# A change to a kernel

A Trainium2 kernel in raw Bass. Each change is traced through the code before it is run; then its result is given, and at the end why.

## The inputs

From the reference program:

~~~python
D_MODEL = 1024
BATCH = 1
SEQ = 256
DEPTH = 2
N_HEADS = 16
HEAD_DIM = D_MODEL // N_HEADS
D_FF = ((8 * D_MODEL // 3 + 127) // 128) * 128
CONV_WIDTH = 3
Q_BLOCK = 128
N_MIXERS = 2
N_MOD = 6
RMS_EPS = 1e-6
N_SB_LAYERS = (DEPTH + 1) // 2
N_FOX_LAYERS = DEPTH // 2
GRID_W = 64
CTX_LEN = 256
N_MIXERS_2 = 4
NORM_EPS = 1e-6
ROPE_THETA = 10000.0
HEAD_DIM_2 = 64
BLOCK = 128
NEG_INF = -1e30
DIFF_HEADS = D_MODEL // (2 * HEAD_DIM_2)
DIFF_V_DIM = 2 * HEAD_DIM_2
DIFF_QK_WIDTH = 2 * DIFF_HEADS * HEAD_DIM_2
DIFF_V_WIDTH = DIFF_HEADS * DIFF_V_DIM
SHORT_CONV_W = 3
WIN_Q_HEADS = D_MODEL // HEAD_DIM_2
WIN_KV_HEADS = 4
WIN_GROUP = WIN_Q_HEADS // WIN_KV_HEADS
WINDOW = 128
SPAN = BLOCK + 2 * WINDOW
CONF_CONV_W = 31
D_FF_2 = -(-(8 * D_MODEL) // (3 * 256)) * 256
_drawn_inputs = setup_inputs
def setup_inputs(seed=0):
    out = dict(first_inputs(seed))
    for name, value in second_inputs(seed + 1).items():
        if name != "x":
            out[name + "_2"] = value
    return out
def setup_inputs(seed=0):
    import zlib
    import numpy as np
    out = dict(_drawn_inputs(seed))
    spreads = {}
    factors = {'g_ffn_post': 2.685,
     'b_conv': 6.979,
     'norm2_2': 3.083,
     'diff_q_norm_2': 8.0,
     'diff_k_norm_2': 8.0,
     'diff_lam_q1_2': 64.0,
     'diff_lam_k1_2': 64.0,
     'diff_lam_q2_2': 8.0,
     'diff_lam_k2_2': 8.0,
     'diff_subln_2': 5.291}
    for name, (base, spread) in spreads.items():
        noise = np.random.default_rng([zlib.crc32(name.encode()), seed]).standard_normal(out[name].shape)
        drawn = base * np.exp(spread * noise) if base else spread * noise
        out[name] = jnp.asarray(drawn.astype(out[name].dtype))
    for name, factor in factors.items():
        out[name] = (out[name] * factor).astype(out[name].dtype)
    return out
~~~

## The kernel

This version passes the check below. Parts that the changes do not touch are left out, as marked.

~~~python
import numpy as np
from contextlib import ExitStack
import concourse.bass as bass
from concourse import mybir
D, S, FF, H, P = 1024, 256, 2816, 16, 128
KT, FT = D // P, FF // P
EPS = 1e-6
NRAW, NSPL = 4, 6
LAYERS = 4
LAM_INIT = 0.8 - 0.6 * float(np.exp(-0.3 * 0))
NEG = -1e30
SM = {}
def _layout():
    at = 0
    for name, n in [(f"g{l}{k}", 8) for l in range(4) for k in "af"] + \
            [(f"gp{l}{k}", 8) for l in range(2) for k in "af"] + \
            [(f"b{l}{p}", 8) for l in range(4) for p in range(6)] + \
            [(f"wc{l}{k}", FT) for l in range(2) for k in range(3)] + [(f"bc{l}", FT) for l in range(2)] + \
            [(f"sc{k}", 8) for k in range(3)] + [("bf", 1)]:
        SM[name] = (at, n)
        at += n
    return at
NSM = _layout()
CHUNKS = []
HALF = {}
def _chunk(array, index, *keys):
    CHUNKS.append((array, index, [len(HALF) + i for i in range(len(keys))]))
    for key in keys:
        HALF[key] = len(HALF)
def _order():
    start = {}
    for l in range(LAYERS):
# ... lines 33 to 56 left out
        start["ffn", l] = len(HALF)
# ... lines 58 to 64 left out
START = _order()
NH = len(HALF)
CHUNK_OF = {n: (c, n - halves[0]) for c, (_, _, halves) in enumerate(CHUNKS) for n in halves}
# ... lines 68 to 70 left out
LO_AHEAD = {0: START["mix", 0] + 14, 1: START["mix", 1] + 15}
HEAD_STEPS = (17, H + 4)
HEADS_AFTER = {}
for _l in range(2):
    for _i in range(16):
        if _i >= 4:
            HEADS_AFTER[LO_AHEAD[_l] + _i] = [(_l, _i - 4)]
    HEADS_AFTER[LO_AHEAD[_l] + 15] += [(_l, s) for s in range(12, HEAD_STEPS[_l])]
UNITS = [2 if g % 3 == 0 else 4 for g in range(6)]
UNIT_LIST = [(g, t) for g in range(6) for t in range(UNITS[g])]
SLOTS = len(UNIT_LIST) + 10
for _u in range(SLOTS):
    _done = sum(1 for u in range(min(_u + 1, len(UNIT_LIST))) if UNIT_LIST[u][1] == UNITS[UNIT_LIST[u][0]] - 1)
    _late = min(max(_u - 24, 0), 4)
    HEADS_AFTER.setdefault(START["mix", 2] + 5 + 4 * _done + _late, []).append((2, _u))
MODS_AT = {}
def _spread(groups, places, first=0, end=None):
    steps = [(l, p, j) for l, p in groups for j in range(8)][first:end]
    for i, step in enumerate(steps):
        MODS_AT.setdefault(places[i * len(places) // len(steps)], []).append(step)
def _plan():
    def heads(l, first, last):
        return [("head", l, s) for s in range(first, last)]
    def halves(first, last):
        return [("lo", n) for n in range(first, last)]
    _spread([(0, 2), (0, 3)], [("head", 0, s + d) for s in range(0, 12, 2) for d in (0, 1, 1)])
    _spread([(0, 4)], heads(0, 13, 17))
# ... lines 98 to 104 stand in the diff
    _spread([(2, 5), (3, 1), (3, 0)], halves(START["ffn", 2] + 6, START["ffn", 2] + 44), 0, 20)
    _spread([(3, 0), (3, 2), (3, 3)], halves(START["ffn", 2] + 44, START["ffn", 2] + 62), 4, 24)
    _spread([(3, 4)], halves(START["mix", 3] + 6, START["ffn", 3] - 4))
    _spread([(3, 5)], halves(START["ffn", 3] + 8, START["ffn", 3] + 44))
_plan()
def _order_of_steps():
    steps = list(STEPS_FIRST)
    for n in range(NH):
        steps += MODS_AT.get(("lo", n), [])
        for place in HEADS_AFTER.get(n, []):
            steps += MODS_AT.get(("head", *place), [])
    return steps
STEP_AT, FIN_AT = {}, {}
def _mod_counts():
    for l, p, j in _order_of_steps():
        for c in rows_of(l, p):
            STEP_AT[l, p, j, c] = len(STEP_AT) + 1
            if (l, p) in ((0, 0), (0, 1)):
                if p == 0 and j % 2:
                    FIN_AT[0, 1, j // 2] = 3 * (j // 2) + 3
            elif j == 7:
                before = max(FIN_AT.values())
                FIN_AT[l, p, c] = before + (2 if p in (1, 4) or (p in (2, 5) and l < 2) else 1)
_mod_counts()
GATES = [(l, p) for l in range(LAYERS) for p in (2, 5)]
GATE_OUT, GATE_IN = {}, {}
def _gate_loads():
    for gate, after, then in (
            ((0, 2), ("wo", 0, 6), ("gate", 0, 0, 0)), ((0, 5), ("down", 0, 14), ("down", 0, 18)),
            ((1, 2), ("q", 1, 3, 0), ("k", 1, 3, 0)), ((1, 5), ("gate", 1, 7, 0), ("gate", 1, 9, 0)),
            ((2, 2), ("d", 4, 0, 0), ("d", 5, 0, 0)), ((2, 5), ("down", 2, 14), ("down", 2, 18)),
            ((3, 2), ("c", 2, 0), ("c", 3, 0)), ((3, 5), ("down", 3, 16), ("down", 3, 20))):
# ... lines 137 to 158 left out
def build(nc, A, out):
# ... lines 160 to 162 left out
    with stack:
# ... lines 164 to 184 left out
        sm = sb("sm", [P, NSM])
# ... lines 186 to 198 left out
        mat = stack.enter_context(nc.psum_tensor("mat", [P, 8, 512], f32))
# ... lines 200 to 205 left out
        s_half, s_prod, s_tile, s_tr, s_trc, s_gate_row = (sem(n) for n in (
            "s_half", "s_prod", "s_tile", "s_tr", "s_trc", "s_gate_row"))
# ... lines 208 to 210 left out
        s_step, s_mod, s_take, s_gate_out, s_gate_in = (sem(n) for n in (
            "s_step", "s_mod", "s_take", "s_gate_out", "s_gate_in"))
# ... lines 213 to 228 left out
        s_gate, s_gconv, s_silu, s_mul, s_ah, s_al = (sem(n) for n in (
            "s_gate", "s_gconv", "s_silu", "s_mul", "s_ah", "s_al"))
        s_glow, s_gsum, s_ulow, s_usum = (sem(n) for n in ("s_glow", "s_gsum", "s_ulow", "s_usum"))
# ... lines 232 to 236 left out
        v01 = att[:, 4096:6144].rearrange("p (t d) -> p t d", t=2)
        kT2 = att[:, 2048:6144].rearrange("p (k t) -> p k t", k=8)
        v2 = att[:, 6144:10240].rearrange("p (t d) -> p t d", t=4)
        cx = begin[:, 11264:13312].rearrange("p (t d) -> p t d", t=2)
        zs = [att[:, 6144 + 384 * i:6144 + 384 * i + 384] for i in range(4)]
        ws = [att[:, 6144 + 384 * i:6144 + 384 * i + 384] for i in range(4, 10)]
        def forget_w(h):
            return ws[h % 3]
        def forget_mask(h):
            return ws[3 + h % 3]
        def forget_sums_of(four):
            if four < 2:
                return xn[:, four, :]
            return tmp[:, 4 * four - 8:4 * four - 6, :].rearrange("p a b -> p (a b)")
        def forget_sums(h):
            return forget_sums_of(h // 4)[:, 256 * (h % 4):256 * (h % 4) + 256]
        tab_rope, tab_qkg, tab_lam = xn[:, 0, 0:512], xn[:, 0, 512:768], xn[:, 0, 768:1024]
        tab_prod = xn[:, 1, 0:128]
        first_row = tmp[0:1, 0:2, :].rearrange("p a b -> p (a b)")
        start_loads = [begin[:, 2048 * i:2048 * i + 2048] for i in (0, 1, 2, 4, 5, 6)]
        pads = att[:, 0:1032].rearrange("p (b i t) -> p b i t", b=2, i=2)
        one_row = ones[0:H, 0:1].to_broadcast([H, S])
        pe, act, dve, pool, sp = nc.tensor, nc.scalar, nc.vector, nc.gpsimd, nc.sync
        def bank(b):
            return mat[:, b, :]
# ... lines 262 to 268 stand in the diff
        def parted_count(l, j):
            return 11 * (l - PARTED[0]) + j
        def high_part(b):
            return mat[:, b:b + 2, 0:256]
        def low_part(b):
            return mat[:, b:b + 2, 256:512]
        def row_bank(l, p):
            return bank(4) if l in PARTED and p == 5 else bank(6)
        CTX_BANK = (5, 7, 4, 6)
        MOD_ROW = [6 * (b // 2) + 3 * (b % 2) for b in range(8)]
        MOD_AT = [0] + [max(FIN_AT[b // 2, 3 * (b % 2) + i, rows_of(b // 2, 3 * (b % 2) + i)[0]] for i in range(2))
                        for b in range(1, 8)]
        CTX_ROW, CTX_AT = 24, max(FIN_AT[2, 0, 2], FIN_AT[2, 1, 2])
        def post_stat(b, t, c):
            return st[:, 8 * (b % 6) + 2 * t + c:8 * (b % 6) + 2 * t + c + 1]
        def norm_sum(b, t, c):
            return st[:, 8 * (b % 6) + 4 + 2 * t + c:8 * (b % 6) + 4 + 2 * t + c + 1]
        def pair_by(b, t, p):
            if b in BY_TILE:
                return "both" if (t, p) == (0, 0) else "act" if t == 0 or p < 2 else "dve"
            if t == 0:
                return "act" if p < 2 else "dve"
            return "both" if p < 2 else "act"
        def pair_bank(b, t, p, copy=0):
            if b in BY_TILE:
                if t == 0:
                    return ((4, 6)[copy], 0) if p == 0 else (5, 0) if p == 1 else (7, 256 * (p - 2))
                return (4, 256 * p) if p < 2 else (6, 256 * (p - 2))
            if t == 0:
                return (4, 256 * p) if p < 2 else (7, 256 * (p - 2))
            return (2 * p + copy, 0) if p < 2 else (7, 256 * (p - 2))
        PAIRS = [(0, p) for p in range(4)] + [(1, p) for p in range(4)]
        SQ, POW, ROW, PROD = {}, {}, {}, {}
        TMA, TMD, HH, HL, TR = {}, {}, {}, {}, {}
        sums = 0
        for b in range(9):
# ... lines 305 to 404 left out
        def sync_program():
            sp.dma_start(first_row, A["crow"][0:1, :]).then_inc(s_cin[0], 16)
            for f, item in enumerate(FETCHES):
# ... lines 408 to 429 left out
                if item in GATE_OUT:
                    gate = GATES.index(GATE_OUT[item])
                    sp.wait_ge(s_take, gate + 1)
                    sp.dma_start(A["gates"][gate:gate + 1, :].rearrange("o (k p) -> (o k) p", p=P), grow[:, :]
                                 ).then_inc(s_gate_out, 16)
                if item in GATE_IN:
                    l, p = GATE_IN[item]
                    gate = GATES.index((l, p))
# ... lines 438 to 445 left out
                if f == 1:
                    sp.dma_start(sm[:, :], A["smalls"]).then_inc(s_small, 16)
# ... lines 448 to 475 left out
        def gate_row(l, p):
            pe.wait_ge(s_mod, FIN_AT[l, p, rows_of(l, p)[0]])
            pe.transpose(row_bank(l, p)[0:8, 0:P], modc[:, 6 * l + p, :], ident[:, :]).then_inc(s_gate_row, 1)
# ... lines 479 to 551 left out
        def token_parts(halves, nk, order, sH, sL, ready, then=None):
            for k, t, *half in order:
                n = halves[k]
# ... lines 555 to 558 left out
                    ready(k, t)
                wh, wl = split_weights(n)
                left, low = sH[:, k, P * t:P * t + P], sL[:, k, P * t:P * t + P]
                for c in chunks:
                    pe.matmul(bank(2 * t + c), left, wh[:, 512 * c:512 * c + 512], start=(k == 0), stop=False)
                for c in chunks:
                    pe.matmul(bank(2 * t + c), left, wl[:, 512 * c:512 * c + 512], start=False, stop=False)
                for c in chunks:
                    m = pe.matmul(bank(2 * t + c), low, wh[:, 512 * c:512 * c + 512], start=False,
                                  stop=(k == nk - 1))
                if t == 1 and chunks[-1] == 1:
                    m.then_inc(s_half, 1)
                elif k == nk - 1:
                    m.then_inc(s_prod, 1)
                if then and (k, t) in then:
                    then[k, t]()
                yield k, t
        def transposes(b, t, first, last, copy=0):
            for p in range(first, last + 1):
                pe.wait_ge(s_row, ROW[b, f"xn{t}{p // 2}"])
                o, at = pair_bank(b, t, p, copy)
                for j in range(2):
                    m = pe.transpose(bank(o)[:, at + P * j:at + P * j + P], xn[:, t, (2 * p + j) * P:(2 * p + j + 1) * P],
                                     ident[:, :])
            m.then_inc(s_tr, 1)
        def tensor_boundary(b):
            transposes(b, 0, 0, 1)
            transposes(b, 0, 2, 3)
            if b == 3:
                gate_row(1, 5)
            if b == 6:
                gate_row(3, 2)
            for p in range(2):
                for copy in range(2):
                    transposes(b, 1, p, p, copy)
            pe.wait_ge(s_tmd, TMD[b, 0, 3])
            transposes(b, 1, 2, 3)
        def by_tile_begin(b):
            transposes(b, 0, 0, 0, 0)
            transposes(b, 0, 0, 0, 1)
            transposes(b, 0, 1, 1)
        def by_tile_second(b):
            pe.wait_ge(s_hh, HH[b, 0, 0])
            transposes(b, 1, 0, 1)
            pe.wait_ge(s_tmd, TMD[b, 0, 0])
            transposes(b, 1, 2, 3)
        def start_tile(k):
            return bank(4 + k // 2)[:, 256 * (k % 2):256 * (k % 2) + 256]
        def tensor_program():
            pe.wait_ge(s_mem, 1)
            pe.wait_ge(s_cin[0], 16)
            for i in range(2):
                m = pe.matmul(bank(i), ones[0:1, :], first_row[:, 512 * i:512 * i + 512], start=True, stop=True)
            m.then_inc(s_crow0, 1)
            pe.wait_ge(s_const, 1)
            for t in range(2):
                if t == 0:
# ... lines 616 to 619 left out
                    m = pe.transpose(start_tile(k)[:, P * t:P * t + P], xn[:, t, P * k:P * k + P], ident[:, :])
                m.then_inc(s_tr, 1)
            for l in range(LAYERS):
                def o_ready(k, t):
                    if t == 0 and l < 2:
                        pe.wait_ge(s_ol, 8 * l + k + 1)
                    elif t == 0 and k % 2 == 0:
                        pe.wait_ge(s_ol, 16 + 4 * (l - 2) + k // 2 + 1)
                    if k == 0 and l == 0:
                        pe.wait_ge(s_w, 16 if t else 10)
                    if (k, t) == (0, 0) and l == 1:
                        pe.wait_ge(s_max, 24)
                        pe.wait_ge(s_w, H + 9)
                    if k == 0 and l == 2:
                        pe.wait_ge(s_ol, 16 + 2)
                    if k == 0 and l == 3:
                        pe.wait_ge(s_row, ROW[6, "b11"])
                order = token_order(KT, [1, 1, 1, 1] if l == 2 else [1, 1, 2])
                if l == 0:
                    order = [(k, 0) for k in range(6)] + [(k, 1) for k in range(4)] + \
                        [(k, 0, c) for c in range(2) for k in (6, 7)] + [(k, 1, c) for c in range(2) for k in range(4, 8)]
                elif l == 1:
                    order = [(k, t) for k in range(4) for t in range(2)] + [(4, 0), (5, 0)] + \
                        [(k, 0, c) for c in range(2) for k in (6, 7)] + [(k, 1, c) for c in range(2) for k in range(4, 8)]
                wo = token_parts(range(HALF["wo", l, 0], HALF["wo", l, 0] + KT), KT, order, oH, oL, o_ready)
                if l < 2:
                    tensor_causal(l, wo)
                elif l == 2:
                    tensor_differential(wo)
                else:
                    tensor_short_conv()
                for _ in wo:
                    pass
                tensor_boundary(2 * l + 1)
                for j in range(11):
                    if l in PARTED:
                        if j >= 2:
                            pe.wait_ge(s_usum, parted_count(l, j - 2) + 1)
                        if j == 0:
                            parted_boundary(HALF["gate", l, j, 0], parted_bank(j, 0), 2 * l + 1)
                        else:
                            parted_product(HALF["gate", l, j, 0], parted_bank(j, 0))
                        if j > 0:
                            pe.wait_ge(s_gsum, parted_count(l, j - 1) + 1)
                        parted_product(HALF["up", l, j, 0], parted_bank(j, 1))
                        continue
                    if j > 0:
                        pe.wait_ge(s_gconv, 2 * (11 * l + j))
                    if j == 0:
                        boundary_product(HALF["gate", l, j, 0], 4, 2 * l + 1)
                    else:
                        feature_product(HALF["gate", l, j, 0], 4)
                    if j > 0:
                        pe.wait_ge(s_mul, 11 * l + j)
                    feature_product(HALF["up", l, j, 0], 7)
                def a_ready(k, t):
                    if t == 0 and k % 2 == 0:
                        pe.wait_ge(s_al, 11 * l + k // 2 + 1)
                    if k == 0:
                        pe.wait_ge(s_row, ROW[2 * l + 1, "b11"])
                    if k == 0 and l in PARTED:
                        pe.wait_ge(s_gsum if t else s_usum, parted_count(l, 10 if t else 9) + 1)
                if l != 1:
                    gate_row(l, 5)
                token_product(range(HALF["down", l, 0], HALF["down", l, 0] + FT), FT, token_order(FT, [1] * 9 + [2], 1 if l < 2 else 2), aH, aL, a_ready)
# ... lines 685 to 704 left out
        def tensor_causal(l, wo):
# ... lines 706 to 725 left out
            if l == 1:
                feature_product(HALF["fg",], 7, tiles=1)
                gate_row(1, 2)
# ... lines 729 to 792 left out
        def tensor_stick_breaking(step):
            pair = step // 2
            if step % 2 == 0:
# ... lines 796 to 798 left out
                if pair == 4:
                    gate_row(0, 2)
# ... lines 801 to 852 left out
        def tensor_differential(wo):
            parts = {20: 1, 21: 1, 22: 1, 23: 1, 24: 1, 25: 2, 26: 1, 27: 2, 28: 2}
            for u in range(SLOTS):
# ... lines 856 to 859 left out
                if u == 1:
                    gate_row(2, 2)
# ... lines 862 to 904 left out
        def tensor_ctx():
            for i in range(4):
                t, g = i // 2, i % 2
                pe.wait_ge(s_crow, t + 1)
                if i == 3:
                    pe.wait_ge(s_take, GATES.index((2, 2)) + 1)
# ... lines 911 to 987 left out
        def hi(count=1):
            for n in range(done_hi[0], min(done_hi[0] + count, NH)):
                c, h = CHUNK_OF[n]
                f = FETCH_OF["w", c]
                act.wait_ge(s_raw[f % NRAW], 16 * (f // NRAW + 1))
                if n >= NSPL:
                    act.wait_ge(s_half, n - NSPL + 1)
                act.activation(whi[:, n % NSPL, :], raw[:, f % NRAW, 1024 * h:1024 * h + 1024], ACT.Copy).then_inc(s_hi, 1)
            done_hi[0] = min(done_hi[0] + count, NH)
        def gate_taken(l, p):
            gate = GATES.index((l, p))
            act.wait_ge(s_gate_row, gate + 1)
            if gate:
                act.wait_ge(s_gate_out, 16 * gate)
            act.activation(grow[:, :], row_bank(l, p)[0:8, 0:P], ACT.Copy).then_inc(s_take, 1)
        def scalar_pair(b, t, *pairs):
            for p in pairs:
# ... lines 1005 to 1008 left out
                for j in range(2):
                    kt, row = 2 * p + j, MOD_ROW[b]
                    y = hH[:, kt, P * t:P * t + P] if both else tmp[:, 2 * t + p // 2, 256 * (p % 2) + P * j:][:, 0:P]
                    m = act.activation(y, bank(o)[:, at + P * j:at + P * j + P], ACT.Identity,
                                       bias=modc[:, row, kt:kt + 1], scale=modc[:, row + 1, kt:kt + 1])
# ... lines 1014 to 1023 left out
        def wait_product(engine, b, t, c):
            if t == 1 and (c == 1 or b in BY_TILE):
                engine.wait_ge(s_half, START["ffn", (b - 1) // 2] if b % 2 else START["mix", b // 2])
            else:
                engine.wait_ge(s_prod, PROD[b, t, c])
        def scalar_square(b, kind, t, c):
# ... lines 1030 to 1040 left out
            if c == 0:
                act.activation(at, at, ACT.Identity, bias=epsc[:, :], scale=1.0 / D).then_inc(s_pow, 1)
# ... lines 1043 to 1047 left out
            act.activation(at, at, ACT.Ln, bias=ahead, scale=1.0 / D).then_inc(s_pow, 1)
            act.wait_ge(s_pow, POW[b, kind, t, 1] - 1)
            act.activation(at, at, ACT.Exp, scale=-0.5).then_inc(s_pow, 1)
        def scalar_boundary(b, early=0):
            low = b <= 4
            if low:
                scalar_square(b, "o", 0, 0)
                hi(early)
                scalar_square(b, "o", 0, 1)
                hi(early)
            scalar_square(b, "x", 0, 0)
            scalar_square(b, "x", 0, 1)
            if low:
                scalar_square(b, "o", 1, 0)
                scalar_square(b, "o", 1, 1)
                scalar_pair(b, 0, 0)
                scalar_square(b, "x", 1, 0)
            else:
                scalar_square(b, "x", 1, 0)
                scalar_pair(b, 0, 0)
            scalar_square(b, "x", 1, 1)
            scalar_pair(b, 0, 1)
            scalar_high(b, 0, 0, 1, 2)
            scalar_pair(b, 1, 0, 1)
            scalar_high(b, 0, 3)
            for p in (2, 3):
                scalar_pair(b, 1, p)
                scalar_high(b, 1, p)
            if b == 3:
                gate_taken(1, 5)
            if b == 6:
                gate_taken(3, 2)
            hi(4)
        def scalar_by_tile(b):
            scalar_square(b, "o", 0, 0)
            scalar_square(b, "o", 0, 1)
            hi(1)
            scalar_square(b, "x", 0, 0)
            scalar_square(b, "x", 0, 1)
            hi(1)
            scalar_pair(b, 0, 0)
            scalar_square(b, "o", 1, 1)
            scalar_pair(b, 0, 1)
            scalar_high(b, 0, 1)
            if b == 2:
                hi(1)
            scalar_pair(b, 0, 2)
            scalar_high(b, 0, 2)
            if b == 2:
                scalar_square(b, "x", 1, 0)
                scalar_square(b, "x", 1, 1)
                hi(1)
            scalar_pair(b, 0, 3)
            scalar_high(b, 0, 3)
            if b == 4:
                scalar_square(b, "x", 1, 0)
                scalar_square(b, "x", 1, 1)
                hi(1)
# ... lines 1106 to 1109 left out
            if b == 4:
                hi(1)
        def start_rows(k):
            return tmp[:, k // 2, 256 * (k % 2):256 * (k % 2) + 256]
        def scalar_program():
# ... lines 1115 to 1120 left out
            act.activation(xn[:, 1, :], x[:, 1, :], ACT.Identity, scale=norm_sum(0, 1, 1)).then_inc(s_xn1, 1)
            hi(1)
            act.wait_ge(s_tr, 2)
            for q in range(4):
# ... lines 1125 to 1127 left out
                for k in (2 * q, 2 * q + 1):
                    act.activation(start_rows(k), start_rows(k) if q == 3 else start_tile(k), ACT.Identity,
                                   bias=modc[:, 0, k:k + 1], scale=modc[:, 1, k:k + 1]).then_inc(s_tma, 1)
# ... lines 1131 to 1133 left out
                if q == 0:
                    hi(1)
                    act.activation(tmp[:, 3, :], bank(7), ACT.Copy).then_inc(s_spare, 1)
                if q < 3:
                    hi(3)
                    if q == 2:
                        hi(1)
            for l in range(LAYERS):
# ... lines 1142 to 1147 left out
                if l in (0, 3):
                    hi(2 if l == 0 else 4)
# ... lines 1150 to 1153 left out
                if l != 1:
                    gate_taken(l, 5)
                if l == 1:
                    hi(6)
# ... lines 1158 to 1163 left out
                    hi(12)
                else:
                    hi(18)
# ... lines 1167 to 1170 left out
        def scalar_causal(l):
            if l == 1:
                hi(6)
            else:
                hi(2)
                act.wait_ge(s_half, HALF["qk", 3] + 1)
                for n, dst in enumerate((qT, kT)):
                    act.activation(dst[:, 0:2, :], two(bank((4, 7)[n])), ACT.Copy, scale=(0.125 if n == 0 else 1.0)
                                   ).then_inc(s_qk, 1)
                hi(2)
            for t in range(2):
# ... lines 1182 to 1186 left out
                hi(1)
            if l == 0:
                act.preload_act_table_set("natural_log_exp_and_others")
            else:
                hi(1)
                gate_taken(1, 2)
                y = tmp[0:H, 2, 256:512]
                act.wait_ge(s_fg, 2)
                act.activation(y, y, ACT.Exp, scale=-1.0).then_inc(s_fga, 1)
                act.wait_ge(s_fga, 1)
                act.activation(y, y, ACT.Ln, bias=1.0).then_inc(s_fga, 1)
            step = scalar_stick_breaking if l == 0 else scalar_forgetting
            at = 0
            for j in range(1 - l, 4):
                if l == 0 and j == 3:
                    act.wait_ge(s_lamv, 1)
                    act.activation(lamc[:, 0:2], lamc[:, 0:2], ACT.Exp).then_inc(s_lame, 1)
                for n, dst in enumerate((qT, kT)):
                    hi(1)
                    if j > 0:
                        step(at)
                    act.wait_ge(s_half, HALF["qk"[n], l, j, 1] + 1)
                    act.activation(dst[:, 2 * j:2 * j + 2, :], two(bank(4 if n == 0 else 7)), ACT.Copy,
                                   scale=(0.125 if n == 0 else 1.0)).then_inc(s_qk, 1)
                    hi(1)
                    if j > 0:
                        step(at + 1)
                        at += 2
            if l == 0:
                scalar_stick_last()
            while l == 1 and at < H + 4:
                step(at)
                if at >= 16:
                    hi(1)
                at += 1
        def out_tile(h):
            return tmp[:, 6 if h // 2 % 2 else 3, 0:256]
        def scalar_out(l, h):
            if h % 2 == 0:
                return
            act.wait_ge(s_val, H * l + h + 1)
            if h >= 5:
                act.wait_ge(s_ol, 8 * l + h // 2 - 1)
            act.activation(out_tile(h), mat[:, 5, 0:256], ACT.Copy).then_inc(s_o, 1)
            act.wait_ge(s_o, 8 * l + h // 2 + 1)
            act.activation(oH[:, h // 2, :], out_tile(h), ACT.Copy).then_inc(s_oh, 1)
        def stick_logs(pair):
            for h in (2 * pair, 2 * pair + 1):
                act.wait_ge(s_min, h + 1)
                act.activation(stick_w(h), stick_w(h), ACT.Exp).then_inc(s_log, 1)
            for i, h in enumerate((2 * pair, 2 * pair + 1)):
                act.wait_ge(s_log, 4 * pair + i + 1)
                act.activation(stick_w(h), stick_w(h), ACT.Ln, bias=1.0).then_inc(s_log, 1)
        def stick_weights(pair):
            for h in (2 * pair, 2 * pair + 1):
                act.wait_ge(s_cum, h + 1)
                act.activation(stick_w(h), bank(stick_bank(h))[:, 0:384], ACT.Exp).then_inc(s_w, 1)
        def scalar_stick_breaking(step):
            pair = step // 2
            if step % 2 == 0:
                if pair > 0:
                    stick_weights(pair - 1)
                stick_logs(pair)
                if pair == 5:
                    gate_taken(0, 2)
# ... lines 1252 to 1264 left out
        def scalar_forgetting(step):
# ... lines 1266 to 1275 left out
            if 0 <= h < H:
                p = zs[h % 4]
                act.wait_ge(s_max, 2 * h + 2)
                act.activation(p[:, 0:128], p[:, 0:128], ACT.Exp, bias=forget_stat(h, 0), scale=-1.0,
                               accum_out=forget_stat(h, 2)).then_inc(s_exp, 1)
                act.activation(p[:, 128:384], p[:, 128:384], ACT.Exp, bias=forget_stat(h, 1), scale=-1.0,
                               accum_out=forget_stat(h, 3)).then_inc(s_exp, 1)
        def scalar_differential():
            for u in range(SLOTS):
                if u == 2:
                    gate_taken(2, 2)
                if 0 < u < len(UNIT_LIST) and ends_group(u - 1):
                    hi(2)
                if 0 < u <= len(UNIT_LIST):
                    scalar_unit(u - 1)
                if u == len(UNIT_LIST):
                    scalar_diff_out(0)
                    scalar_diff_out(1)
                    hi(2)
# ... lines 1295 to 1299 left out
                if ends_group(u):
                    hi(2)
# ... lines 1302 to 1307 left out
                if 25 <= u < 29:
                    hi(1)
            scalar_diff_out(3)
        def scalar_power(ss, n, sem_in, value, sem_out, made):
            act.wait_ge(sem_in, value)
            act.activation(ss, ss, ACT.Ln, bias=epsc[:, :], scale=1.0 / n).then_inc(sem_out, 1)
            act.wait_ge(sem_out, made)
            act.activation(ss, ss, ACT.Exp, scale=-0.5).then_inc(sem_out, 1)
# ... lines 1316 to 1337 left out
        def scalar_ctx(t):
# ... lines 1339 to 1341 left out
            for j in range(4):
                m = act.activation(y[:, P * j:P * j + P], bank(CTX_BANK[2 * t + 1])[:, P * j:P * j + P], ACT.Identity,
                                   bias=modc[:, CTX_ROW, 4 + j:5 + j], scale=modc[:, CTX_ROW + 1, 4 + j:5 + j])
# ... lines 1345 to 1364 left out
        def scalar_diff_position(position):
            n = step_at(position)
            if n is not None:
                for m in range(2):
# ... lines 1369 to 1373 left out
                    act.activation(second_map() if m else weights_tile(n), bank(4 + m), ACT.Exp,
                                   bias=diff_stat(n, m), accum_out=diff_stat(n, 2 + m)).then_inc(s_dexp, 1)
# ... lines 1376 to 1378 left out
                act.activation(weights_tile(n), bank(6), ACT.Copy).then_inc(s_dw, 1)
            n = step_at(position - 2)
            if n is not None:
                act.wait_ge(s_dval, n + 1)
                act.activation(diff_out(n), bank(7)[:, 0:P], ACT.Identity, scale=diff_stat(n, 4)).then_inc(s_xo, 1)
                act.wait_ge(s_xo, n + 1)
                act.activation(weights_tile(n)[:, 0:P], diff_out(n), ACT.Square, accum_out=diff_stat(n, 7)).then_inc(s_xsq, 1)
                scalar_power(diff_stat(n, 7), 128, s_xsq, n + 1, s_xpow, 2 * n + 1)
        def scalar_short_conv():
            for j in range(4):
                hi(1)
                act.wait_ge(s_half, HALF["c", j, 1] + 1)
                if j >= 2:
                    act.wait_ge(s_pb, j - 1)
                act.activation(tmp[:, 4 + j % 2, :], bank((4, 7)[(3 * j) % 2]), ACT.Copy).then_inc(s_cev, 1)
                hi(4)
                act.wait_ge(s_cm, j + 1)
                act.activation(oH[:, 2 * j:2 * j + 2, :], two(tmp[:, j % 3, :]), ACT.Copy).then_inc(s_oh, 1)
                hi(1)
        def gate_low(j):
            return two(tmp[:, 3 + j % 2, :])
        def up_low(j):
            return two(tmp[:, 5 + j % 2, :])
        def scalar_parted(l, j):
# ... lines 1403 to 1413 stand in the diff
            act.activation(up_low(j), low_part(parted_bank(j, 1)), ACT.Copy).then_inc(s_ulow, 1)
            hi(1)
            act.wait_ge(s_mul, 11 * l + j + 1)
            act.activation(aH[:, 2 * j:2 * j + 2, :], two(y), ACT.Copy).then_inc(s_ah, 1)
        def scalar_ffn(l):
            for j in range(11):
                if l == 0 and 3 <= j < 5:
                    act.wait_ge(s_cin[j - 2], 16)
                    act.activation(cB[:, j - 2, :], cB[:, j - 2, :], ACT.Silu).then_inc(s_c, 1)
                y, g = tmp[:, j % 3, :], bank(4)
                hi(1)
                act.wait_ge(s_half, HALF["gate", l, j, 1] + 1)
                if l in PARTED:
                    scalar_parted(l, j)
                    continue
                if j >= 3:
                    act.wait_ge(s_al, 11 * l + j - 2)
                for n in range(2):
                    bias, w2 = (sm[:, SM[name][0] + 2 * j + n:SM[name][0] + 2 * j + n + 1]
                                for name in (f"bc{l}", f"wc{l}2"))
                    m = act.activation(y[:, 256 * n:256 * n + 256], g[:, 256 * n:256 * n + 256], ACT.Identity, bias=bias,
                                       scale=w2)
                m.then_inc(s_gate, 1)
                hi(1)
                act.wait_ge(s_gconv, 2 * (11 * l + j) + 2)
                act.activation(y, y, ACT.Silu).then_inc(s_silu, 1)
                hi(1)
                act.wait_ge(s_mul, 11 * l + j + 1)
                act.activation(aH[:, 2 * j:2 * j + 2, :], two(y), ACT.Copy).then_inc(s_ah, 1)
                hi(1)
        done_lo = [0]
        def lo(count=1):
            for n in range(done_lo[0], min(done_lo[0] + count, NH)):
                c, h = CHUNK_OF[n]
                f = FETCH_OF["w", c]
                dve.wait_ge(s_hi, n + 1)
                dve.tensor_tensor(out=wlo[:, n % NSPL, :], in0=raw[:, f % NRAW, 1024 * h:1024 * h + 1024],
                                  in1=whi[:, n % NSPL, :].bitcast(f32), op=ALU.subtract).then_inc(s_lo, 1)
                for step in MODS_AT.get(("lo", n), []):
                    mod_step(*step)
            done_lo[0] = min(done_lo[0] + count, NH)
# ... lines 1455 to 1481 left out
        def mod_column(l, p, c):
            y, o = modc[:, mod_row(l, p, c), :], SM[f"b{l}{p}"][0]
            dve.wait_ge(s_step, STEP_AT[l, p, 7, c])
            dve.tensor_tensor(out=y, in0=y, in1=sm[:, o:o + 8], op=ALU.add).then_inc(s_mod, 1)
            if p in (1, 4):
                o = SM[f"g{l}" + ("a" if p == 1 else "f")][0]
                dve.wait_ge(s_mod, FIN_AT[l, p, c] - 1)
                dve.scalar_tensor_tensor(out=y, in0=y, scalar=1.0, in1=sm[:, o:o + 8], op0=ALU.add, op1=ALU.mult
                                         ).then_inc(s_mod, 1)
            if p in (2, 5) and l < 2:
                o = SM[f"gp{l}" + ("a" if p == 2 else "f")][0]
                dve.wait_ge(s_mod, FIN_AT[l, p, c] - 1)
                dve.tensor_tensor(out=y, in0=y, in1=sm[:, o:o + 8], op=ALU.mult).then_inc(s_mod, 1)
        def start_columns(q):
            at = slice(2 * q, 2 * q + 2)
            b, g = ([SM[name][0] + 2 * q for name in names] for names in (("b00", "b01"), ("g0a",)))
            dve.wait_ge(s_step, STEP_AT[0, 0, 2 * q + 1, 0])
            dve.tensor_tensor(out=modc[:, 0, at], in0=modc[:, 0, at], in1=sm[:, b[0]:b[0] + 2], op=ALU.add).then_inc(s_mod, 1)
            dve.tensor_tensor(out=modc[:, 1, at], in0=modc[:, 1, at], in1=sm[:, b[1]:b[1] + 2], op=ALU.add).then_inc(s_mod, 1)
            dve.wait_ge(s_mod, 3 * q + 2)
            dve.scalar_tensor_tensor(out=modc[:, 1, at], in0=modc[:, 1, at], scalar=1.0, in1=sm[:, g[0]:g[0] + 2], op0=ALU.add,
# ... lines 1503 to 1506 left out
        def vector_pair(b, t, p):
# ... lines 1508 to 1510 left out
            for j in range(2):
                kt = 2 * p + j
                m = dve.tensor_scalar(pair_tile(t, p)[:, j], bank(o)[:, at + P * j:at + P * j + P],
                                      modc[:, row + 1, kt:kt + 1], modc[:, row, kt:kt + 1], ALU.mult, ALU.add)
# ... lines 1515 to 1536 left out
        def vector_added(b, t, c):
            cs = slice(512 * c, 512 * c + 512)
            dve.wait_ge(s_row, ROW[b, f"b{t}1" if b in BY_TILE and t else f"b{t}{c}"])
            if b <= 4:
                dve.wait_ge(s_pow, POW[b, "o", t, 1])
                m = dve.scalar_tensor_tensor(out=x[:, t, cs], in0=xn[:, t, cs], scalar=post_stat(b, t, 1), in1=x[:, t, cs],
                                             op0=ALU.mult, op1=ALU.add)
            else:
                m = dve.tensor_tensor(out=x[:, t, cs], in0=x[:, t, cs], in1=xn[:, t, cs], op=ALU.add)
# ... lines 1546 to 1668 left out
        def vector_causal(l):
# ... lines 1670 to 1674 left out
            else:
                lo(1)
                z, y, bf = tmp[0:H, 2, 0:256], tmp[0:H, 2, 256:512], sm[0:H, SM["bf"][0]:SM["bf"][0] + 1]
                dve.wait_ge(s_half, HALF["fg",] + 1)
                dve.tensor_scalar(z, bank(7)[0:H, 0:256], bf, None, ALU.add).then_inc(s_fg, 1)
# ... lines 1680 to 1709 left out
        def vector_tables():
# ... lines 1711 to 1726 left out
            dve.tensor_reduce(lamc[:, 0:2], w, AX.X, ALU.add).then_inc(s_lamv, 1)
            dve.wait_ge(s_subln, 16)
            dve.tensor_scalar(subln[:, :], subln[:, :], 1.0 - LAM_INIT, None, ALU.mult).then_inc(s_tabs, 1)
        def vector_lambda():
# ... lines 1731 to 1733 left out
            dve.tensor_scalar(lamc[:, 2:3], lamc[:, 2:3], -LAM_INIT, None, ALU.add).then_inc(s_lamv, 1)
# ... lines 1735 to 1773 left out
        def vector_forgetting(step):
# ... lines 1775 to 1787 left out
            if h < H:
# ... lines 1789 to 1793 left out
                for i, cs in enumerate((slice(0, 128), slice(128, 384))):
                    dve.tensor_tensor_reduce(out=p[:, cs], in0=z[:, cs], in1=y[:, cs], op0=ALU.add, op1=ALU.min, scale=-1.0,
# ... lines 1796 to 1829 left out
        def vector_ctx_rows(t):
            dve.wait_ge(s_trc, 2 * t + 1)
            dve.wait_ge(s_mod, CTX_AT)
            for j in range(4):
                m = dve.tensor_scalar(ctx_tile(2 * t)[:, P * j:P * j + P], bank(CTX_BANK[2 * t])[:, P * j:P * j + P],
                                      modc[:, CTX_ROW + 1, j:j + 1], modc[:, CTX_ROW, j:j + 1], ALU.mult, ALU.add)
# ... lines 1836 to 1842 left out
        def vector_unit_sums(g, t):
            i = QKU[g, t]
            dve.wait_ge(s_dsq, i + 1)
            dve.tensor_reduce(norm_stat(i), square_tile(i).rearrange("p (h d) -> p h d", h=8), AX.X, ALU.add
# ... lines 1847 to 1870 left out
        def vector_unit_rope(g, t):
# ... lines 1872 to 1879 left out
            dve.tensor_tensor(out=rope_tile(i), in0=rope_tile(i), in1=unit_tile(i), op=ALU.add).then_inc(s_ropv, 1)
# ... lines 1881 to 1896 left out
        def vector_diff_weights(position):
            n = step_at(position)
            if n is not None:
# ... lines 1900 to 1907 left out
                dve.scalar_tensor_tensor(out=weights_tile(n), in0=second_map(), scalar=q[:, 2:3], in1=weights_tile(n),
                                         op0=ALU.mult, op1=ALU.add).then_inc(s_comb, 1)
        def vector_short_conv():
            dve.memset(att[:, 0:1032], 0.0).then_inc(s_pad, 1)
            dve.wait_ge(s_pad, 1)
            for j in range(4):
                pb, y = pads[:, j % 2], tmp[:, j % 3, :]
                yv = two(y)
                w = [[sm[:, SM[f"sc{k}"][0] + 2 * j + n:SM[f"sc{k}"][0] + 2 * j + n + 1] for k in range(3)] for n in range(2)]
# ... lines 1917 to 1919 left out
                dve.tensor_tensor(out=pb[:, :, 1:257], in0=two(bank((4, 7)[(3 * j + 1) % 2])), in1=two(tmp[:, 4 + j % 2, :]),
                                  op=ALU.mult).then_inc(s_pb, 1)
                lo(1)
                dve.wait_ge(s_pb, j + 1)
                if j >= 3:
                    dve.wait_ge(s_oh, 20 + j - 2)
                for n in range(2):
                    m = dve.tensor_scalar(yv[:, n], pb[:, n, 1:257], w[n][1], None, ALU.mult)
                m.then_inc(s_cv, 1)
                for i, (k, at) in enumerate(((0, 0), (2, 2))):
                    dve.wait_ge(s_cv, 3 * j + i + 1)
                    for n in range(2):
                        m = dve.scalar_tensor_tensor(out=yv[:, n], in0=pb[:, n, at:at + 256], scalar=w[n][k], in1=yv[:, n],
                                                     op0=ALU.mult, op1=ALU.add)
                    m.then_inc(s_cv, 1)
                lo(1)
                dve.wait_ge(s_half, HALF["b", j, 1] + 1)
                dve.wait_ge(s_cv, 3 * j + 3)
                dve.tensor_tensor(out=y, in0=bank((4, 7)[(3 * j + 2) % 2]), in1=y, op=ALU.mult).then_inc(s_cm, 1)
                dve.wait_ge(s_oh, 20 + j + 1)
                dve.tensor_tensor(out=oL[:, 2 * j:2 * j + 2, :], in0=yv, in1=oH[:, 2 * j:2 * j + 2, :].bitcast(f32),
                                  op=ALU.subtract).then_inc(s_ol, 1)
                lo(1)
        def vector_ffn(l):
# ... lines 1944 to 1950 stand in the diff
                        at = 2 - back
                        if back == 0:
                            dve.wait_ge(s_gconv, 2 * (11 * l + j) + 1)
                        for n in range(2):
# ... lines 1955 to 1967 stand in the diff
                    dve.tensor_tensor(out=u, in0=high_part(parted_bank(j, 1)), in1=u, op=ALU.add).then_inc(s_usum, 1)
                    dve.wait_ge(s_usum, i + 1)
                else:
                    dve.wait_ge(s_half, HALF["up", l, j, 1] + 1)
                    u = two(bank(7))
                dve.wait_ge(s_silu, 11 * l + j + 1)
                dve.tensor_tensor(out=y, in0=u, in1=y, op=ALU.mult).then_inc(s_mul, 1)
                if l in PARTED:
                    lo(1)
                dve.wait_ge(s_ah, 11 * l + j + 1)
                dve.tensor_tensor(out=aL[:, 2 * j:2 * j + 2, :], in0=y, in1=aH[:, 2 * j:2 * j + 2, :].bitcast(f32),
                                  op=ALU.subtract).then_inc(s_al, 1)
                if l not in PARTED:
                    lo(1)
        def pool_power(ss, n, sem_in, value, sem_out, made):
            pool.wait_ge(sem_in, value)
            pool.tensor_scalar(ss, ss, 1.0 / n, EPS, ALU.mult, ALU.add).then_inc(sem_out, 1)
            pool.wait_ge(sem_out, made - 1)
            pool.tensor_tensor(out=ss, in0=ss, in1=phalf[:, :], op=ALU.pow).then_inc(sem_out, 1)
        def pool_program():
            pool.wait_ge(s_mem, 1)
            pool.affine_select(out=ident[:, :], in_=ident[:, :], compare_op=ALU.not_equal, fill=1.0, base=0,
                               pattern=[[-1, P]], channel_multiplier=1).then_inc(s_const, 1)
            pool.affine_select(out=tri_neg[:, :], in_=ones_neg[:, :], compare_op=ALU.is_ge, fill=0.0, base=0,
# ... lines 1992 to 2033 left out
def kernel(**inputs):
# ... lines 2035 to 2037 left out
    I = {k: np.asarray(v) for k, v in inputs.items() if k.startswith(("win_", "cf_")) is False}
# ... lines 2039 to 2074 left out
    for l in range(4):
# ... lines 2076 to 2081 left out
        if b == 0:
            parts[f"gp{l}a"], parts[f"gp{l}f"] = I["g_mix_post"][i], I["g_ffn_post"][i]
            for k in range(3):
                parts[f"wc{l}{k}"] = I["w_conv"][i, k]
            parts[f"bc{l}"] = I["b_conv"][i]
# ... lines 2087 to 2091 left out
    arrays["smalls"] = np.ascontiguousarray(np.concatenate([cols(parts[n]) for n in SM], axis=1))
# ... lines 2093 to 2122 left out
~~~

## The check

Each version is built for the chip and then run in the instruction-level simulator with its race detector on. The run must end, and the outputs must be finite and agree with the reference within bounds. A version can fail by a data race, a semaphore race, a deadlock, NaN or inf, wrong values, a read of memory that it has not written, or a refusal by the build. The simulator fills memory that was never written with NaN and refuses most reads of bytes that still belong to an earlier tile. The race detector takes semaphore waits and drains, with what follows from them, as order. Queue order serves between TensorE's matmuls and transposes, except in the row-tile case below; on another engine it does not order a compute instruction's write after an earlier compute instruction's read, whatever the distance. It also counts as data races, when nothing orders them, two engines on one PSUM bank and 32-partition quadrant, reads included; two matmuls from different row tiles of one tiling mode into one bank and quadrant; and two Pool instructions in which different Q7 cores both read or both write the same 16 partitions, the cores being counted from each operand's start partition. A wait on an engine's compute instruction covers its earlier compute instructions. Most reads of SBUF or PSUM bytes last written under another tensor's name are refused, padding included.

## Change 1, to the kernel above

~~~diff
--- before.py
+++ after.py
@@ -98,7 +98,7 @@
     _spread([(0, 5), (1, 1), (1, 0)], halves(START["ffn", 0] + 4, START["ffn", 0] + 46))
     _spread([(1, 2), (1, 3)], halves(START["ffn", 0] + 46, START["ffn", 0] + 66))
     _spread([(1, 4), (1, 5)], heads(1, 0, 16))
-    _spread([(2, 1)], halves(START["ffn", 1] + 8, START["ffn", 1] + 46))
+    _spread([(2, 1)], halves(START["ffn", 1] + 4, START["ffn", 1] + 46))
     _spread([(2, 0), (2, 2)], halves(START["ffn", 1] + 46, START["ffn", 1] + 64))
     _spread([(2, 3)], heads(2, 6, 10))
     _spread([(2, 4)], heads(2, 16, 19))
@@ -262,7 +262,7 @@
         def two(v):
             return v.rearrange("p (a b) -> p a b", a=2)
         BY_TILE = (2, 4)
-        PARTED = (2, 3)
+        PARTED = (1, 2, 3)
         PARTED_BANKS = (5, 0, 2)
         def parted_bank(j, up):
             return PARTED_BANKS[(2 * j + up) % 3]
@@ -1403,11 +1403,23 @@
             i, y = parted_count(l, j), tmp[:, j % 3, :]
             if i >= 2:
                 act.wait_ge(s_gsum, i - 1)
+            if l < 2 and j >= 2:
+                act.wait_ge(s_gconv, 2 * (11 * l + j - 1))
             act.activation(gate_low(j), low_part(parted_bank(j, 0)), ACT.Copy).then_inc(s_glow, 1)
             hi(1)
             act.wait_ge(s_gsum, i + 1)
+            if l < 2:
+                if j >= 3:
+                    act.wait_ge(s_al, 11 * l + j - 2)
+                for n in range(2):
+                    bias, w2 = (sm[:, SM[name][0] + 2 * j + n:SM[name][0] + 2 * j + n + 1] for name in (f"bc{l}", f"wc{l}2"))
+                    m = act.activation(y[:, 256 * n:256 * n + 256], gate_low(j)[:, n], ACT.Identity, bias=bias, scale=w2)
+                m.then_inc(s_gate, 1)
+                hi(1)
+                act.wait_ge(s_gconv, 2 * (11 * l + j) + 2)
             act.activation(y, y, ACT.Silu).then_inc(s_silu, 1)
-            hi(1)
+            if l >= 2:
+                hi(1)
             act.wait_ge(s_half, HALF["up", l, j, 1] + 1)
             if i >= 2:
                 act.wait_ge(s_mul, 11 * l + j - 1)
@@ -1944,7 +1956,18 @@
             for j in range(11):
                 y, g = two(tmp[:, j % 3, :]), two(bank(4))
                 lo(1)
+                if l in PARTED:
+                    i = parted_count(l, j)
+                    dve.wait_ge(s_glow, i + 1)
+                    if j >= 3 and l >= 2:
+                        dve.wait_ge(s_al, 11 * l + j - 2)
+                    dve.tensor_tensor(out=gate_low(j) if l < 2 else y, in0=high_part(parted_bank(j, 0)), in1=gate_low(j),
+                                      op=ALU.add).then_inc(s_gsum, 1)
+                    lo(1)
                 if l < 2:
+                    if l in PARTED:
+                        g = gate_low(j)
+                        dve.wait_ge(s_gsum, i + 1)
                     dve.wait_ge(s_gate, 11 * l + j + 1)
                     for back in (1, 0):
                         w = [sm[:, SM[f"wc{l}{back}"][0] + 2 * j + n:SM[f"wc{l}{back}"][0] + 2 * j + n + 1] for n in range(2)]
@@ -1955,13 +1978,7 @@
                             m = dve.scalar_tensor_tensor(out=y[:, n, at:256], in0=g[:, n, 0:256 - at], scalar=w[n],
                                                          in1=y[:, n, at:256], op0=ALU.mult, op1=ALU.add)
                         m.then_inc(s_gconv, 1)
-                else:
-                    i = parted_count(l, j)
-                    dve.wait_ge(s_glow, i + 1)
-                    if j >= 3:
-                        dve.wait_ge(s_al, 11 * l + j - 2)
-                    dve.tensor_tensor(out=y, in0=high_part(parted_bank(j, 0)), in1=gate_low(j), op=ALU.add).then_inc(s_gsum, 1)
-                lo(2)
+                lo(1 if l in PARTED else 2)
                 if l in PARTED:
                     u = up_low(j)
                     dve.wait_ge(s_ulow, i + 1)
~~~

### Trace

1. The hunks in order.
 - `_spread([(2, 1)], halves(START["ffn", 1] + 4, ...))`: the 8 mod steps of (2, 1) spread over 42 places instead of 38. It touches `MODS_AT`, `STEP_AT`, `FIN_AT` and the `modc` rows of (2, 1).
 - `PARTED = (1, 2, 3)`: alters `parted_count`, `row_bank`, the PE product loop, `a_ready`, `scalar_ffn` and `vector_ffn` for l = 1. PSUM banks 0 to 6 and `tmp` 3 to 6 are involved.
 - `scalar_parted`: a `s_gconv` wait before the low copy, then for l < 2 a `s_al` wait, two Identity activations into `y`, `s_gate`, and a `s_gconv` wait. One `hi(1)` becomes conditional.
 - `vector_ffn`: the `s_glow` wait and `s_gsum` add move ahead of the convolution; for l < 2 the sum goes into `gate_low(j)` and becomes `g`.
 - `vector_ffn`: the old else branch is removed, and `lo(2)` becomes `lo(1)` when parted.

2. The mod spread. Place i is `places[i * 42 // 8]`, so the steps fall at offsets 4, 9, 14, 19, 25, 30, 35 and 40 from `START["ffn", 1]`. All lie before offset 46, where (2, 0) and (2, 2) begin. `_mod_counts` walks the same `MODS_AT`, so its counters follow the new placement. The column order stays (2, 1) before (2, 0). The body of `mod_step` is left out; this hunk shows no disagreement of its own.

3. `parted_count`. `PARTED[0]` is now 1, so l = 1 gives 0 to 10, l = 2 gives 11 to 21, and l = 3 gives 22 to 32. `s_glow`, `s_gsum`, `s_ulow` and `s_usum` each gain one increment per j in the new layer.
 - First trip, l = 1, j = 0: DVE waits `s_glow >= 1`, which ACT's first low copy gives.
 - Middle, j = 5: ACT waits `s_gsum >= 4`, the sum of j = 3, before the low copy.
 - Last, j = 10: PE's down product waits `s_usum >= 10` at t = 0 and `s_gsum >= 11` at t = 1.
 - For l = 2, j = 0: i = 11, and ACT waits `s_mul >= 21`, long met. The counts agree.

4. Is `gate_low(j)` overwritten while the convolution still reads it? It is `tmp[:, 3 + j % 2]`, so j = 2 reuses the slot of j = 0. ACT waits `s_gconv >= 2 * (11 + 2 - 1) = 24`. The convolution of j = 0 ends at 2 * 11 + 2 = 24. At j = 10 the wait is 40, and j = 8 ends at 2 * 19 + 2 = 40. ACT's own Identity read of the slot precedes `s_gate`, which DVE awaits before convolving, so the same wait covers it. This closes.

5. Are the sum and the Identity ordered? DVE adds `high_part` to `gate_low(j)` and increments `s_gsum`; ACT waits `s_gsum >= i + 1`, and DVE itself waits the same before using `g`. The in-place add names the same elements in input and output. `y` is `tmp[:, j % 3]`, and ACT's wait `s_al >= 11 * l + j - 2` covers j - 3: at j = 3, `s_al >= 12` is the low part of j = 0. DVE writes `y` only after `s_gate`. Shapes: `gate_low(j)[:, n]` is [P, 256], and `g[:, n, 0:256 - at]` is a slice of it. Closed.

6. Do the look-ahead counts change? ACT for l = 1: one `hi` before the call, one after the low copy, one after `s_gate`, and one after the up copy, which is 4 among the printed calls, like the 4 of the old branch. DVE: `lo` 1 + 1 + 1 + 1 = 4 against 1 + 2 + 1 = 4. Between ACT's low copy and its `s_gsum` wait, DVE needs only `s_glow`; between `s_gate` and silu, DVE needs only `s_gate` and its own `s_gconv`. No circular wait shows here.

7. `row_bank` for (1, 5): `bank(4) if l in PARTED and p == 5 else bank(6)`. It was bank 6 and is now bank 4. The users are `gate_row(1, 5)` and `gate_taken(1, 5)`. Unlike the other layers, l = 1 skips the late call: `if l != 1: gate_row(l, 5)`. Its row is made in `tensor_boundary(3)`, after `transposes(b, 0, 0, 1)` and `transposes(b, 0, 2, 3)`. What does bank 4 hold there?

8. b = 3 is not in `BY_TILE = (2, 4)`, so `pair_bank(3, 0, p)` returns `(4, 256 * p)` for p < 2. The first call writes all 512 columns of bank 4 on all 128 partitions. Pairs p = 2, 3 go to bank 7, and tile 1 goes to banks 0 to 3 and then 7. The former row bank 6 was free in this boundary; bank 4 is not. `gate_row(1, 5)` writes `bank(4)[0:8, 0:P]`, on top of partitions 0 to 7 of the first transposed block of pair 0.

9. Who reads those bytes, and does PE wait for that reader? `pair_by(3, 0, p)` gives "act" for p < 2. ACT reads `bank(o)[:, at + P * j:at + P * j + P]` in `scalar_pair(3, 0, 0)`, that is bank 4 columns 0:256, and columns 256:512 in `scalar_pair(3, 0, 1)`. The only wait in `gate_row` is `pe.wait_ge(s_mod, FIN_AT[...])`. The (1, 5) steps are spread over `heads(1, 0, 16)`, all placed by half `LO_AHEAD[1] + 15`, in layer 1's mixer. The column is finished by DVE before boundary 3, so the wait is met early and says nothing of ACT's pair reads.

10. Could the intervening `transposes(3, 0, 2, 3)` order it? Its wait is `s_row >= ROW[3, "xn01"]`, for the second half of the tile 0 normalised rows. Those rows need the tile 0 statistic, from `scalar_square(b, "x", 0, 1)`. In `scalar_boundary(3)` that square comes before `scalar_pair(b, 0, 0)`, with both tile 1 "o" squares between. `scalar_pair(b, 0, 1)` comes later still, after both tile 1 "x" squares. The "xn01" producer's own issue order is left out, but its data do not depend on any pair read. The wait that looks like a guard, `TMD[b, 0, 3]`, stands after `gate_row` and protects bank 7, which DVE reads. No printed wait makes PE wait for ACT on bank 4.

11. The consequence. The TensorE write and the ACT read share bank 4, quadrant 0, with no order. The Trainium skill's PSUM page says two engines in one bank and 32-partition quadrant at once collide, and asks for semaphore guards by bank and quadrant. Here even the bytes overlap, so if the write goes first, features of pair 0 take gate values for 128 tokens on 8 partitions. `gate_taken(1, 5)` stands after all pair reads in `scalar_boundary`; that orders its read after the row is made, but not the row's write after the pairs.

12. Is another fault met earlier? `parted_boundary(..., 5, 3)` uses banks 5 and 6, neither of them a pair bank of boundary 3, and its body is left out. It comes after `tensor_boundary(3)` in PE order in any case. The gate row of (0, 5) stays in bank 6, since l = 0 is not parted. Layers 2 and 3 make their p = 5 rows after the 11 products, as before. The earlier program is touched by nothing else printed.

13. Weighing. The new counters and the convolution protocol balance, and a hang is not indicated. The fault met first is the move of row (1, 5) to bank 4 while boundary 3's pairs 0 and 1 occupy it. Wrong values would follow if the race went unreported, but the missing order between the PE write and ACT's `scalar_pair(3, 0, 0)` and `(3, 0, 1)` reads holds independently of timing. The forecast is a data race on PSUM bank 4.

Verdict before the run: it fails with a data race (chance of passing: 5 in 100).

### Result

The version failed with a data race.

~~~text
PsumBankConflict: PSUM bank conflict (core 0): Activation READ(mat) and the earlier PE WRITE(mat) both use PSUM bank 4, partitions 0-31, and nothing orders them: the earlier instruction is PE instruction #2852 and engine Activation is only synchronized with PE instructions through #2847.
Prior Instruction I-3897 :  PE Matmult wait:S[s_mod]>=29 out=[dt.float32@mat_set+2048:[[4096, 8], [1, 128]]] in=[dt.float32@ident_set:[[128, 128], [1, 128]], dt.float32@modc_set+88:[[208, 128], [1, 8]]] start_tensor_calc=True stop_tensor_calc=True is_transpose=True tile_size=(128, 32) tile_position=(0, 0)  update:S[s_gate_row]++1
Current Instruction I-10020 : ACT Activation wait:S[s_mod]>=27 out=[dt.float32@tmp_set:[[3584, 128], [1, 128]]] in=[dt.float32@mat_set+2048:[[4096, 128], [1, 128]], dt.float32@modc_set+72:[[208, 128], [1, 1]], dt.float32@modc_set+80:[[208, 128], [1, 1]], 0] func=ActivationFunctionType.Identity 
~~~

## Trying a fix

Steps 7 to 10 found it. PE instruction #2852, waiting only `s_mod>=29`, is `gate_row(1, 5)` at `mat_set+2048`, which is bank 4. The Activation Identity with `s_mod>=27` is a pair read of that address in boundary 3. `PARTED = (1, 2, 3)` moved the row there; bank 6 would meet gate product 0.

~~~diff
--- before.py
+++ after.py
@@ -585,6 +585,4 @@
             transposes(b, 0, 0, 1)
             transposes(b, 0, 2, 3)
-            if b == 3:
-                gate_row(1, 5)
             if b == 6:
                 gate_row(3, 2)
@@ -594,4 +592,7 @@
             pe.wait_ge(s_tmd, TMD[b, 0, 3])
             transposes(b, 1, 2, 3)
+            if b == 3:
+                pe.wait_ge(s_hh, HH[b, 0, 1])
+                gate_row(1, 5)
         def by_tile_begin(b):
             transposes(b, 0, 0, 0, 0)
~~~

`scalar_high(3, 0, 0, 1, 2)` follows both bank 4 pair reads on Activation, so its `s_hh` count for pair 1 should order them before the row. All transposes are issued by then, so no cycle is visible, and the parted products leave bank 4 alone until the row is taken. The risk is that the left-out tables may lack `HH[3, 0, 1]` or count it differently, and that the first race hid another in the newly parted layer. Chance of passing: 80 in 100.

The patched version passed the check.

The run confirms that the moved row and its new wait pass with layer 1 parted; nothing was run on a chip. This cures the fault. The row now follows all of boundary 3's transposes, and the wait likely includes high copies beyond the two pair reads. That `HH[3, 0, 1]` counts Activation's copy was a guess at left-out lines, and the pass supports it. The printed code shows no second place.

## Why change 1 failed

The deciding rule, no unordered use of one bank and quadrant by two engines, is in the message and on the PSUM page of the Trainium skill. Before the change layer 1 was not parted, so its p = 5 row went to bank 6, which boundary 3's pairs do not use. A chip can give wrong values: the bytes overlap, so pair 0 can read gate values, and simultaneous access raises `PSUM_COLLISION` (not run).

The trace in hindsight. The forecast was right, and by the real cause. Steps 7 to 10 decided it, and the message confirms them.

Step 2 left `mod_step` unseen, step 10 the issue order behind "xn01", and step 12 the body of `parted_boundary`. The finding rests only on the second, since an "xn01" producer issued behind the pair reads could have ordered them before the row. The message settles that doubt: nothing orders the row write and the pair read. The counter balances of steps 3 to 6 are supported by the patched version, which keeps those lines and passes.

To carry over. When a layer is added to a set such as `PARTED`, list every helper that tests membership; if one moves a PSUM row to another bank, check who still reads that bank where the row is made, and whether the new products use the old bank.
